# A change to a kernel

A Trainium2 kernel in raw Bass. Each change is traced through the code before it is run; then its result is given, and at the end why.

## The inputs

From the reference program:

~~~python
D_MODEL = 1024
BATCH = 1
SEQ = 256
DEPTH = 1
CTX_LEN = 256
GRID_W = 64
POOL_WINDOWS = (2, 4, 8, 16)
POOL_GROUPS = len(POOL_WINDOWS)
POOL_GROUP_DIM = 128
POOL_WIDTH = POOL_GROUPS * POOL_GROUP_DIM
GLA_HEADS = 4
GLA_DK = D_MODEL // 2
GLA_DV = D_MODEL
GLA_HK = GLA_DK // GLA_HEADS
GLA_HV = GLA_DV // GLA_HEADS
GLA_GATE_RANK = 16
GLA_GATE_NORMALIZER = 16.0
GLA_CHUNK = 64
N_BRANCHES = 2
IN_WIDTHS = (POOL_WIDTH, GLA_DK, GLA_DK, GLA_DV, GLA_DV, N_BRANCHES * D_MODEL, 2 * GLA_GATE_RANK)
IN_SPLITS = tuple(int(s) for s in np.cumsum(IN_WIDTHS)[:-1])
D_IN = int(sum(IN_WIDTHS))
N_GROUPS = 4
EXPERTS_PER_GROUP = 8
N_EXPERTS = N_GROUPS * EXPERTS_PER_GROUP
TOP_K_IN_GROUP = 2
D_EXPERT = D_MODEL // 2
MOD_CHUNKS = 6
EPS = 1e-6
DEPTH_2 = 2
HEAD_DIM = 64
N_MIXERS = 2
MOBA_HEADS = 16
MOBA_BLOCK = 256
MOBA_TOPK = 3
MOBA_Q_CHUNK = 32
DIL_GROUPS = ((128, 1), (512, 4), (2048, 16))
DIL_HEADS_PER_GROUP = 4
DIL_HEADS = DIL_HEADS_PER_GROUP * len(DIL_GROUPS)
def setup_inputs(seed=0):
    out = dict(first_inputs(seed))
    for name, value in second_inputs(seed + 1).items():
        if name != "x":
            out[name + "_2"] = value
    return out
def setup_inputs(seed=0):
    import zlib
    import numpy as np
    out = dict(_drawn_inputs(seed))
    spreads = {}
    factors = {'c_ctx': 3.33,
     'norm1_g': 3.456,
     'gla_a2_f': 3.613,
     'gla_a2_b': 3.747,
     'gla_onorm_g': 6.762,
     'pool_scale': 3.187,
     'router_grp_b': 64.0,
     'router_exp_b': 64.0,
     'norm2_g': 8.0}
    for name, (base, spread) in spreads.items():
        noise = np.random.default_rng([zlib.crc32(name.encode()), seed]).standard_normal(out[name].shape)
        drawn = base * np.exp(spread * noise) if base else spread * noise
        out[name] = jnp.asarray(drawn.astype(out[name].dtype))
    for name, factor in factors.items():
        out[name] = (out[name] * factor).astype(out[name].dtype)
    return out
~~~

## The kernel

This version passes the check below. Parts that the changes do not touch are left out, as marked.

~~~python
import numpy as np
import concourse.bass as bass
from concourse import mybir
from contextlib import ExitStack
P = 128
D = 1024
KT = D // P
T = 256
TT = T // P
CH = 64
NCH = T // CH
NH = 4
HV = 256
DK = NH * P
RANK = 16
POOLG = 4
WINDOWS = (2, 4, 8, 16)
NE, NG, EG = 32, 4, 8
DE = 512
FF = 4096
SLAB = 4096
HD = 64
MOBA_H, DIL_H, DIL_SLOTS = 16, 12, 4
DIL = ((128, 1), (512, 4), (2048, 16))
EPS, LN_EPS = 1e-6, 1e-5
ALPHA = 4.0 ** 0.25
# ... lines 27 to 30 left out
SC_W = 384
# ... lines 32 to 43 left out
        lo = np.clip(t % CH - w // 2, 0, CH)
        hi = np.clip(t % CH + w // 2, 0, CH)
        inside = chunk & (s % CH >= lo) & (s % CH < hi)
        parts[f"pool{g}"] = inside / (hi - lo) - (s == t)
    half = HD // 2
# ... lines 49 to 57 left out
    parts["cos"] = np.tile(np.cos(ang).astype(np.float32).T, (4, 1))
    parts["sin"] = np.tile(np.sin(ang).astype(np.float32).T, (4, 1))
# ... lines 60 to 66 left out
    at, cols, n = {}, [], 0
    for name, a in parts.items():
        a = np.asarray(a, np.float32)
        at[name] = (n, a.shape[1])
# ... lines 71 to 82 left out
CONST_AT, _ = constants()
# ... lines 84 to 92 left out
SETS = ([(h,) for h in range(MOBA_H)], [tuple(j + DIL_SLOTS * g for g in range(3)) for j in range(DIL_SLOTS)])
# ... lines 94 to 100 left out
    order = [("mod", s) for s in range(4)]
# ... lines 102 to 112 left out
def bank_plan():
    order = [("vectors", 0, "V")]
# ... lines 115 to 143 left out
    order += [("rank", 0, "V")]
    order += [("moe", (turn, kind, j), o) for turn in range(TURNS) for kind, j, o in TURN]
    order += [("norm", 3, "A")]
    for l in range(2):
# ... lines 148 to 154 stand in the diff
            if i + 1 < len(sets):
                order += [(f"sc{l}", (i + 1, j), "V") for j in range(len(sets[i]))]
# ... lines 157 to 163 stand in the diff
        order += [("mean", 2 * l + 1, "V"), ("norm", 5 + 2 * l, "A")]
    order += [("out", i, "A") for i in range(4)]
    return order
# ... lines 167 to 176 stand in the diff
    AX = mybir.AxisListType
    ctx = ExitStack()
    with ctx:
        def sem(name):
            return ctx.enter_context(nc.semaphore(name))
        def sb(name, shape):
            return ctx.enter_context(nc.sbuf_tensor(name, shape, F32))
        NC = sum(w for _, w in CONST_AT.values())
        const = sb("const", [P, NC])
        def C(name):
            o, w = CONST_AT[name]
# ... lines 188 to 200 stand in the diff
        RING = 4
        slot = [at(SLAB * i, SLAB) for i in range(RING)]
        xT = at(16 * K1, KT, T)
        hT = at(18 * K1, KT, T)
        sq = at(20 * K1, KT, T)
# ... lines 206 to 237 left out
        ys = at(o_ + 4608, D)
        dslab = [at((30 + 4 * j) * K1, SLAB) for j in range(3)]
        dhid = at(42 * K1, 4, T)
# ... lines 241 to 263 stand in the diff
        lrT = at(36 * K1, 4, T)[0:RANK]
        decay = sb("decay", [P, 2, NH, NCH])
        oss = sb("oss", [P, TT, NH])
# ... lines 267 to 283 left out
        OPENED = 2
        ring = ctx.enter_context(nc.psum_tensor("ring", [P, RB, 512], F32))
        acc = ctx.enter_context(nc.psum_tensor("acc", [P, KT, T], F32))
# ... lines 287 to 289 left out
        masks_in = sem("masks_in")
        landed = [sem(f"slab_landed{i}") for i in range(RING)]
        used = sem("slab_used")
        bank_full = sem("bank_full")
        freed = {"V": sem("bank_freed_by_vector"), "A": sem("bank_freed_by_scalar")}
        d_landed = sem("dense_slabs_landed")
        d_used = sem("dense_expert_used")
        d_full = sem("dense_bank_full")
        d_act = sem("dense_scalar_done")
# ... lines 299 to 305 stand in the diff
        def freed_by(g):
            return freed[OWNER[g]], sum(o == OWNER[g] for o in OWNER[:g + 1])
        def moved(eng, name, i):
            eng.wait_ge(*freed_by(BANK_AT[name, i]))
# ... lines 310 to 314 left out
        def turn_moved(eng, it, kind, j, back=0):
            g = TURN_AT[kind, j]
            o = TURN[g][2]
# ... lines 318 to 323 stand in the diff
            l, i = (0, k) if k < len(SETS[0]) else (1, k - len(SETS[0]))
            return f"pt{l}", (i, len(SETS[l][i]) - 1)
        def slab_freed(n):
            name, s = SLABS[n]
            if name == "moe":
# ... lines 329 to 346 stand in the diff
                bank_use = ({"gla_br": "ygla", "w_o": "mix"}.get(name, name), 2 * s + 1)
            return bank_full, BANK_AT[bank_use] + 1
        def w_in(s):
            return a["w_in"][0][:, 512 * s:512 * s + 512].rearrange("(k p) n -> p k n", p=P)
        def slab_source(name, s):
            if name == "mod":
                return a["w_mod"][0][:, 512 * s:512 * s + 512].rearrange("(k p) n -> p k n", p=P)
            if name == "w_in":
                return w_in(s)
            if name == "pool_br":
                return a["w_pool_br"][0].rearrange("(k p) n -> p k n", p=P)
            if name in ("gla_br", "w_o"):
                w = a["w_gla_br" if name == "gla_br" else "w_o"][0]
                return w[:, 512 * s:512 * s + 512].rearrange("(k p) n -> p k n", p=P)
            l = int(name[-1])
            if name[:-1] == "qkv":
                w = a[("moba", "dil")[l] + "_w_qkv_2"][0]
                return w[:, 512 * s:min(512 * s + 512, w.shape[1])].rearrange("(k p) n -> p k n", p=P)
            if name[:-1] == "proj":
                w = a[("moba", "dil")[l] + "_w_o_2"][0]
                return w[:, 512 * s:512 * s + 512].rearrange("(k p) n -> p k n", p=P)
            if name[:-1] == "ff_in":
                return a["mlp_w_in_2"][l][:, 512 * s:512 * s + 512].rearrange("(k p) n -> p k n", p=P)
            return a["mlp_w_out_2"][l][512 * s:512 * s + 512, :].rearrange("(k p) n -> p k n", p=P)
        def view(n, k, w):
            return slot[n % RING][:, 0:k * w].rearrange("p (k n) -> p k n", k=k)
        block = ctx.enter_context(nc.Block())
        @block.sync
        def _(sp):
# ... lines 376 to 383 left out
            for (name, s), n in SLAB_AT.items():
                if (name, s) == ("qkv0", RING):
                    sp.wait_ge(G["flag_ready"], 1)
                    with sp.If(sp.value_load(flag[0:1, 0:1]) > 0):
                        with sp.Fori(0, NE) as e:
                            sp.wait_ge(d_used, e + 1)
                            for j in range(3):
                                src = expert_source(j, e)
# ... lines 392 to 396 left out
                elif s == RING:
                    with sp.Fori(0, NE // 4 - 1) as it:
                        for j in range(RING, RING + per):
                            what, before = slab_freed(moe0 + j - RING)
                            sp.wait_ge(what, it * len(TURN) + before)
                            src = expert_source(j % 3, it * 4 + j // 3)
# ... lines 403 to 409 left out
        def _(act):
            n_step = [0]
            def link(ins):
                n_step[0] += 1
                ins.then_inc(a_step, 1)
                act.wait_ge(a_step, n_step[0])
            def take(name, i):
                act.wait_ge(bank_full, BANK_AT[name, i] + 1)
                return bank_of(name, i)
# ... lines 419 to 447 left out
            def square(src, k):
                act.activation(sq, src, ACT.Square).then_inc(G["sq_ready"], 1)
# ... lines 450 to 534 left out
            for i in range(4):
                tt, q = divmod(i, 2)
                act.activation(ttok[:, tt, 512 * q:512 * q + 512], take("ttok", i), ACT.Copy).then_inc(freed["A"], 1)
            with act.Fori(0, TURNS) as it:
                def out_of(kind, j, dst, b, func=ACT.Copy):
                    act.wait_ge(bank_full, turn_full(it, kind, j))
# ... lines 541 to 547 left out
            act.wait_ge(G["flag_ready"], 1)
            with act.If(act.value_load(flag[0:1, 0:1]) > 0):
                with act.Fori(0, NE) as e:
                    act.wait_ge(d_full, e * 5 + 1)
                    act.activation(dcomb, d_bank(0)[:, 0:T], ACT.Copy).then_inc(d_act, 1)
# ... lines 553 to 580 stand in the diff
                                   accum_out=ssum[:, k % 2, 1:2]).then_inc(G["exp_ready"], 1)
                exps(0)
# ... lines 583 to 603 stand in the diff
                ins.then_inc(freed["A"], 1)
        NSM = len(SMALLS)
        @block.vector
        def _(dve):
            n_step = [0]
            def link(ins):
                n_step[0] += 1
                ins.then_inc(v_step, 1)
                dve.wait_ge(v_step, n_step[0])
            def take(name, i):
                dve.wait_ge(bank_full, BANK_AT[name, i] + 1)
                return bank_of(name, i)
            dve.memset(scol[:, :, :], 0.0).then_inc(G["scol_zero"], 1)
            dve.memset(oeps[:, 0:1], EPS)
            dve.memset(oeps[:, 1:2], LN_EPS).then_inc(G["eps_ready"], 1)
# ... lines 619 to 621 left out
            def col(name, k, n=1):
                o = COL[name][0] + k
                return cols[:, o:o + n]
# ... lines 625 to 645 left out
            def normed(k, src, dst, scale, shift):
                moved(dve, "norm", k)
                link(dve.reciprocal(std[:, :], std[:, :]))
                link(dve.tensor_tensor(sq, src, std[:, :].unsqueeze(1).to_broadcast([P, KT, T]), ALU.mult))
                for kt in range(KT):
                    if shift is None:
                        ins = dve.tensor_scalar(dst[:, kt, :], sq[:, kt, :], scale(kt), None, ALU.mult)
                    else:
                        ins = dve.tensor_scalar(dst[:, kt, :], sq[:, kt, :], scale(kt), shift(kt), ALU.mult, ALU.add)
                    ins.then_inc(G["h_ready"], 1)
                dve.wait_ge(G["h_ready"], KT * (k + 1))
            normed(0, cT, cT, lambda kt: scale1[:, 1, kt:kt + 1], lambda kt: mod[:, kt, 1:2])
            dve.sem_inc(G["rstd_read"], 1)
# ... lines 659 to 715 left out
                dve.tensor_tensor(v, v, orstd[:, tt, :].unsqueeze(2).to_broadcast([P, NH, HV]), ALU.mult).then_inc(G["on_ready"], 1)
# ... lines 717 to 748 left out
                dve.tensor_tensor(z, z, v, ALU.add).then_inc(G["z_ready"], 1)
# ... lines 750 to 756 left out
            dve.sem_inc(G["resid_ready"], 1)
# ... lines 758 to 773 left out
            dve.tensor_tensor(r4[:, 0, :, :], lgg, bc(r1[:, 0, :], NG), ALU.subtract).then_inc(G["lg_diff"], 1)
# ... lines 775 to 788 left out
            dve.tensor_tensor(r1[:, 5, :], r1[:, 4, :], r1[:, 2, :], ALU.subtract).then_inc(G["lg_diff"], 1)
# ... lines 790 to 817 left out
            dve.tensor_scalar(flag[:, :], n_over[:, 0:1], float(CAP), None, ALU.is_gt).then_inc(G["flag_ready"], 1)
            slot_row = C("slot")
            with dve.Fori(0, TURNS) as it:
# ... lines 821 to 832 left out
                    dve.tensor_copy(dst, b).then_inc(freed["V"], 1)
                out_of("x", 1, xs[:, 4:8, :, :], turn_bank("x", 1).rearrange("p (k j s) -> p k j s", k=4, j=EXPERTS_PER_TURN))
                out_of("w", 1, putT[:, 2:4, :], turn_bank("w", 1).rearrange("p (j t) -> p j t", j=2))
                for j in range(EXPERTS_PER_TURN):
                    out_of("up3", j, h3, turn_bank("up3", j))
                    dve.wait_ge(bank_full, turn_full(it, "t3", j))
                    turn_moved(dve, it, "t1", j)
                    b = turn_bank("t3", j).rearrange("p (k s) -> p k s", k=4)[:, :, 0:SLOTS]
                    dve.tensor_tensor(hidT, s1, b, ALU.mult).then_inc(freed["V"], 1)
                    out_of("down1", j, ys[:, 512:1024], turn_bank("down1", j))
            dve.wait_ge(used, OPENED + NE)
            dve.wait_ge(G["flag_ready"], 1)
            with dve.If(dve.value_load(flag[0:1, 0:1]) > 0):
                dve.sem_inc(d_used, 1)
                with dve.Fori(0, NE) as e:
                    dve.wait_ge(d_used, e + 1)
                    dve.tensor_copy(dcol, over[:, :, bass.ds(e, 1)].to_broadcast([P, TT, P])).then_inc(G["dcol_ready"], 1)
                    for i in range(2):
                        dve.wait_ge(d_act, e * 3 + (2 + i))
                        v = dsilu[:, 2 * i:2 * i + 2, :]
                        dve.tensor_tensor(v, v, dcomb.unsqueeze(1).to_broadcast([P, 2, T]), ALU.mult).then_inc(G["dsilu_scaled"], 1)
                        dve.wait_ge(G["dsilu_scaled"], e * 2 + (i + 1))
                        dve.wait_ge(d_full, e * 5 + (3 + 2 * i))
# ... lines 856 to 888 stand in the diff
                    s_ = sc[:, k % 2, 0:n, :]
                    for j in range(n):
# ... lines 891 to 897 stand in the diff
                    link(dve.tensor_reduce(mx[:, k % 2, 1:2], s_[:, :, P:SC_W], AX.XY, ALU.max))
                    dve.tensor_scalar(mx[:, k % 2, :], mx[:, k % 2, :], -(HD ** -0.5), None, ALU.mult).then_inc(G["max_ready"], 1)
                def probs(i):
                    k = k0 + i
                    n = len(sets[i])
                    s_ = sc[:, k % 2, 0:n, :]
                    dve.wait_ge(G["exp_ready"], k + 1)
# ... lines 905 to 934 stand in the diff
                g = BANK_AT[name, i]
                if g >= RB:
                    pe.wait_ge(*freed_by(g - RB))
                return bank_of(name, i)
            def arrive(name, s, k, w):
                n = SLAB_AT[name, s]
                pe.wait_ge(landed[n % RING], 16 * (n // RING + 1))
                return view(n, k, w)
            def full(ins):
                ins.then_inc(bank_full, 1)
            def done(ins):
                ins.then_inc(used, 1)
            def turn(name, i, src, tt, q):
                b = bank(name, i)
                for j in range(4):
                    kt = 4 * q + j
                    ins = pe.transpose(b[:, j * P:(j + 1) * P], src[:, tt, kt * P:(kt + 1) * P], ident)
                full(ins)
            def fmajor(b, w, x, m0, n, ks=KT):
                for j in range(n):
                    for kt in range(ks):
                        ins = pe.matmul(b[:, j * T:(j + 1) * T], w[:, kt, m0 + j * P:m0 + (j + 1) * P], x[:, kt, :],
                                        start=(kt == 0), stop=(kt == ks - 1))
                return ins
            def tmajor(b, w, x, tt, ks=KT, n=512):
                for kt in range(ks):
                    ins = pe.matmul(b[:, 0:n], x[:, kt, tt * P:(tt + 1) * P], w[:, kt, 0:n], start=(kt == 0), stop=(kt == ks - 1))
                return ins
# ... lines 963 to 972 left out
            def modulate(s):
# ... lines 974 to 977 left out
                for half in range(2):
                    for g in range(4):
                        kt = 4 * half + g
# ... lines 981 to 989 left out
            def norm_sum(name, k, src):
                b = bank(name, k)
                for kt in range(KT):
                    ins = pe.matmul(b[:, 0:T], ones, src[:, kt, :], start=(kt == 0), stop=(kt == KT - 1))
                full(ins)
# ... lines 995 to 1236 left out
            with pe.If(pe.value_load(flag[0:1, 0:1]) > 0):
                with pe.Fori(0, NE) as e:
                    pe.wait_ge(d_landed, e * 48 + 48)
                    pe.wait_ge(G["dcol_ready"], e + 1)
                    w1, w3 = (dslab[j].rearrange("p (k n) -> p k n", k=KT) for j in range(2))
                    w2 = dslab[2].rearrange("p (k n) -> p k n", k=4)
# ... lines 1243 to 1245 left out
                    for i in range(2):
                        if i == 1:
                            pe.wait_ge(d_act, e * 3 + 1)
                        for n, w in ((1 + 2 * i, w1), (2 + 2 * i, w3)):
                            fmajor(d_bank(n), w, hT, 2 * i * P, 2).then_inc(d_full, 1)
                    pe.wait_ge(d_vec, e * 2 + 2)
                    for kt in range(4):
                        for m in range(KT):
# ... lines 1254 to 1286 stand in the diff
                def scores(i):
                    for j, h in enumerate(sets[i]):
                        b = bank(f"sc{l}", (i, j))
                        o = HD * (h % 2)
                        q_, k_ = qk[o:o + HD, h // 2, :], qk[o:o + HD, nt + h // 2, :]
# ... lines 1292 to 1294 left out
                for i in range(len(sets)):
# ... lines 1296 to 1298 left out
                    pe.wait_ge(G["p_ready"], k + 1)
# ... lines 1300 to 1304 left out
                    for j, h in enumerate(sets[i]):
                        moved(pe, f"pt{l}", (i, j))
                        b = bank(f"pv{l}", (i, j))
                        o = HD * (h % 2)
                        hv = slice(h * HD, (h + 1) * HD)
                        pe.matmul(b[o:o + HD, 0:P], vt[:, 0, hv], pT[:, j, 0:P], start=True, stop=True)
# ... lines 1311 to 1344 stand in the diff
                b = bank("out", i)
                for j in range(4):
                    ins = pe.transpose(b[:, j * P:(j + 1) * P], xT[:, 4 * q + j, tt * P:(tt + 1) * P], ident)
# ... lines 1348 to 1365 left out
~~~

## The check

Each version is built for the chip and then run in the instruction-level simulator with its race detector on. The run must end, and the outputs must be finite and agree with the reference within bounds. A version can fail by a data race, a semaphore race, a deadlock, NaN or inf, wrong values, a read of memory that it has not written, or a refusal by the build. The simulator fills memory that was never written with NaN and refuses most reads of bytes that still belong to an earlier tile. The race detector takes semaphore waits and drains, with what follows from them, as order. Queue order serves between TensorE's matmuls and transposes, except in the row-tile case below; on another engine it does not order a compute instruction's write after an earlier compute instruction's read, whatever the distance. It also counts as data races, when nothing orders them, two engines on one PSUM bank and 32-partition quadrant, reads included; two matmuls from different row tiles of one tiling mode into one bank and quadrant; and two Pool instructions in which different Q7 cores both read or both write the same 16 partitions, the cores being counted from each operand's start partition. A wait on an engine's compute instruction covers its earlier compute instructions. Most reads of SBUF or PSUM bytes last written under another tensor's name are refused, padding included.

## Change 1, to the kernel above

~~~diff
--- before.py
+++ after.py
@@ -148,7 +148,7 @@
         nt = 8 if l == 0 else 6
         order += [(f"qk{l}", i, "A") for i in range(nt)]
         order += [(f"rot{l}", i, "V") for i in range(nt)]
-        order += [(f"val{l}", i, "A") for i in range(4)]
+        order += [(f"val{l}", i, "A") for i in range(4 if l == 0 else 3)]
         sets = SETS[l]
         order += [(f"sc{l}", (0, j), "V") for j in range(len(sets[0]))]
         for i in range(len(sets)):
@@ -157,7 +157,7 @@
             for j in range(len(sets[i])):
                 order += [(f"pt{l}", (i, j), "A")]
             for j in range(len(sets[i])):
-                order += [(f"pv{l}", (i, j), "A")]
+                order += [(f"pv{l}", (i, j), "V")]
         order += [(f"proj{l}", i, "V") for i in range(4)]
         order += [("mean", 2 * l, "V"), ("norm", 4 + 2 * l, "A")]
         order += [(f"ff{l}", i, "A") for i in range(FF // 256)]
@@ -167,10 +167,14 @@
 SLAB_AT = slab_plan()
 _ORDER = bank_plan()
 SLABS = list(SLAB_AT)
+HALVES = [(name, s, u) for name, s in SLABS[SLAB_AT["qkv0", 0]:] for u in range(1 if (name, s) == ("qkv1", 4) else 2)]
+HALF_AT = {key: n for n, key in enumerate(HALVES)}
+WB = 2
 BANK_AT = {(name, i): n for n, (name, i, _) in enumerate(_ORDER)}
 OWNER = [o for _, _, o in _ORDER]
 def build(nc, a, out):
     F32 = mybir.dt.float32
+    F32R = mybir.dt.float32r
     U32 = mybir.dt.uint32
     ALU = mybir.AluOpType
     ACT = mybir.ActivationFunctionType
@@ -188,13 +192,15 @@
             return const[:, o:o + w]
         ident, ones = C("ident"), C("ones")
         K1 = 1024
-        ARENA = 45 * K1
-        arena = sb("arena", [P, ARENA])
+        ARENA = 44 * K1 + 9 * SC_W
+        arena_at = -(-nc.sbuf_base // 32) * 32
+        slots_mem = sb("slots", [P, 16 * K1])
+        arena = sb("arena", [P, ARENA - 16 * K1])
         def at(o, *dims):
             n = int(np.prod(dims))
             assert o + n <= ARENA
             names = " ".join(f"x{i}" for i in range(len(dims)))
-            v = arena[:, o:o + n]
+            v = slots_mem[:, o:o + n] if o + n <= 16 * K1 else arena[:, o - 16 * K1:o - 16 * K1 + n]
             if len(dims) == 1:
                 return v
             return v.rearrange(f"p ({names}) -> p {names}", **{f"x{i}": d for i, d in enumerate(dims)})
@@ -241,23 +247,40 @@
         dsilu = at(43 * K1, 4, T)
         dcol = at(44 * K1, TT, P)
         dcomb = at(44 * K1 + 256, T)
-        qk_raw = at(22 * K1, 16, T)
-        qk = at(26 * K1, 16, T)
-        vt = at(30 * K1, TT, D)
-        attT = at(32 * K1, KT, T)
-        sc = at(34 * K1, 2, 3, SC_W)
-        pT = at(37 * K1, 3, SC_W)
-        masks = at(39 * K1, 4, SC_W)
-        hff = at(22 * K1, FF // P, T)
-        w_lr = sb("w_lr", [P, KT, 2 * RANK])
-        w_pool = sb("w_pool", [P, POOLG, P])
-        w_rt = sb("w_rt", [P, KT, NG + NE])
+        def split_at(name, o, *dims):
+            t = nc.alloc_sbuf_tensor_at(name, [P, int(np.prod(dims))], F32R, offset=arena_at + 4 * o)
+            names = " ".join(f"x{i}" for i in range(len(dims)))
+            return t[:, :].rearrange(f"p ({names}) -> p {names}", **{f"x{i}": d for i, d in enumerate(dims)})
+        xhi = split_at("xhi", 18 * K1, KT, T)
+        xlo = split_at("xlo", 22 * K1, KT, T)
+        whi = split_at("whi", 24 * K1, WB, SLAB // 2)
+        wlo = split_at("wlo", 28 * K1, WB, SLAB // 2)
+        qk_raw = at(32 * K1, 16, T)
+        qk = at(36 * K1, 16, T)
+        vt = at(40 * K1, TT, D)
+        atthi = split_at("atthi", 42 * K1, KT, T)
+        attlo = split_at("attlo", 32 * K1, KT, T)
+        pT = at(34 * K1, 3, SC_W)
+        sc = at(44 * K1, 2, 3, SC_W)
+        masks = at(44 * K1 + 6 * SC_W, 3, SC_W)
+        hsq = at(44 * K1, 2, 512)
+        hffhi = split_at("hffhi", 32 * K1, FF // P, T)
+        HLO = 16
+        hfflo_a = split_at("hfflo_a", 40 * K1, HLO, T)
+        hfflo_b = split_at("hfflo_b", 20 * K1, 8, T)
+        hfflo_c = split_at("hfflo_c", 45 * K1, 8, T)
+        def hfflo(i, n=1):
+            t, i = (hfflo_a, i) if i < HLO else (hfflo_b, i - HLO) if i < HLO + 8 else (hfflo_c, i - HLO - 8)
+            return t[:, i:i + n, :]
+        w_pool = at(45 * K1, POOLG, P)
+        w_lr = at(45 * K1 + 512, KT, 2 * RANK)
+        w_rt = at(45 * K1 + 768, KT, NG + NE)
         a2 = at(42 * K1, 2, DK)[0:RANK]
         ab = at(43 * K1, 2, DK)[0:1]
         rb = sb("rb", [1, NG + NE])
         rows = sb("rows", [P, 2, P])
         cols = sb("cols", [P, NVEC + NLN])
-        scol = sb("scol", [P, KT, 32])
+        scol = at(45 * K1 + 1056, KT, 32)
         mod = sb("mod", [P, 6 * KT, 2])
         scale1 = sb("scale1", [P, 3, KT])
         std = sb("std", [P, T])
@@ -299,7 +322,7 @@
         d_vec = sem("dense_hidden_ready")
         v_step = sem("vector_step")
         a_step = sem("scalar_step")
-        names = "chosen_ready flag_ready pick_ready put_ready dcol_ready dsilu_scaled ff_ready scol_zero scol_ready sq_ready rstd_read h_ready ez_ready ostd_ready on_ready z_ready resid_ready lg_diff rexp_ready comb_ready rot_ready max_ready exp_ready p_ready out_stored eps_ready".split()
+        names = "whi_ready split_ready xhi_ready xlo_ready acc_out cen_ready atthi_ready chosen_ready flag_ready pick_ready put_ready dcol_ready dsilu_scaled ff_ready scol_zero scol_ready sq_ready rstd_read h_ready ez_ready ostd_ready on_ready z_ready resid_ready lg_diff rexp_ready comb_ready rot_ready max_ready exp_ready p_ready out_stored eps_ready".split()
         G = {n: sem(n) for n in names}
         def bank_of(name, i):
             return ring[:, BANK_AT[name, i] % RB, :]
@@ -318,6 +341,26 @@
             per = sum(x[2] == o for x in TURN)
             before = sum(x == o for x in OWNER[:m0]) - back * per + sum(x[2] == o for x in TURN[:g + 1])
             eng.wait_ge(freed[o], it * per + before)
+        def finished(h):
+            name, s, u = HALVES[h]
+            l, i = int(name[-1]), 2 * s + u
+            if name[:-1] == "ff_out":
+                return used, OPENED + NE + 2 * (FF // 512) * l + i + 1
+            if name[:-1] == "ff_in":
+                name = f"ff{l}"
+            elif name[:-1] == "qkv":
+                nt = 8 if l == 0 else 6
+                name, i = (f"qk{l}", i) if i < nt else (f"val{l}", i - nt)
+            return bank_full, BANK_AT[name, i] + 1
+        def half_of(h):
+            name, s, u = HALVES[h]
+            src = slab_source(name, s)
+            k, w = src.shape[1], src.shape[2]
+            raw = view(SLAB_AT[name, s], k, w)
+            raw = raw[:, 2 * u:2 * u + 2, :] if name[:-1] == "ff_out" else raw[:, :, 256 * u:256 * u + 256]
+            k, w = raw.shape[1], raw.shape[2]
+            hi, lo = (t[:, h % WB, 0:k * w].rearrange("p (k n) -> p k n", k=k) for t in (whi, wlo))
+            return raw, hi, lo
         def d_bank(n):
             return ring[:, n % RB, :]
         def last_pt(k):
@@ -329,18 +372,13 @@
                 e, j = divmod(s, 3)
                 turn, e = divmod(e, EXPERTS_PER_TURN)
                 return bank_full, BANK_AT["moe", (turn, ("up1", "up3", "down1")[j], e)] + 1
-            if name[:-1] == "ff_out":
-                return used, OPENED + NE + (FF // 512) * int(name[-1]) + s + 1
+            if n >= SLAB_AT["qkv0", 0]:
+                return G["split_ready"], max(h for h, (nm, s_, _) in enumerate(HALVES) if (nm, s_) == (name, s)) + 1
             if name == "w_in":
                 bank_use = {0: ("u", 1), 1: ("qT", 1), 2: ("kc", 1), 3: ("v", 3), 4: ("v", 7), 5: ("g", 1), 6: ("g", 3)}.get(s)
                 bank_use = bank_use or ("gate", 2 * (s - 7) + 1)
             elif name == "mod":
                 bank_use = ("mod_rows", s)
-            elif name[:-1] == "qkv":
-                nt = 8 if name[-1] == "0" else 6
-                bank_use = ("qk" + name[-1], 2 * s + 1) if s < nt // 2 else ("val" + name[-1], 3)
-            elif name[:-1] == "ff_in":
-                bank_use = ("ff" + name[-1], 2 * s + 1)
             elif name == "pool_br":
                 bank_use = ("ypool", 3)
             else:
@@ -553,28 +591,50 @@
                     for i in range(2):
                         act.wait_ge(d_full, e * 5 + (2 + 2 * i))
                         act.activation(dsilu[:, 2 * i:2 * i + 2, :], d_bank(1 + 2 * i).rearrange("p (k t) -> p k t", k=2), ACT.Silu).then_inc(d_act, 1)
-            act.wait_ge(G["resid_ready"], 2)
-            square(xT, 3)
+            def split_hi(h):
+                if h >= len(HALVES):
+                    return
+                name, s, _ = HALVES[h]
+                n = SLAB_AT[name, s]
+                act.wait_ge(landed[n % RING], 16 * (n // RING + 1))
+                if h >= WB:
+                    act.wait_ge(*finished(h - WB))
+                raw, hi, _ = half_of(h)
+                act.activation(hi, raw, ACT.Copy).then_inc(G["whi_ready"], 1)
+            def squares(k, ready):
+                for i in range(4):
+                    ready(i)
+                    act.activation(sq[:, 2 * i:2 * i + 2, :], xT[:, 2 * i:2 * i + 2, :], ACT.Square).then_inc(G["sq_ready"], 1)
+            def x_high(k):
+                for i in range(4):
+                    act.wait_ge(G["h_ready"], KT * k + 2 * i + 2)
+                    act.activation(xhi[:, 2 * i:2 * i + 2, :], xT[:, 2 * i:2 * i + 2, :], ACT.Copy).then_inc(G["xhi_ready"], 1)
+            squares(3, lambda i: act.wait_ge(G["acc_out"], i + 1))
+            for h in range(WB):
+                split_hi(h)
             norm_std(3, 0)
-            act.dma_start(masks, a["masks"]).then_inc(masks_in, 16)
-            hq = [0]
+            x_high(3)
             for l in range(2):
-                nt = 8 if l == 0 else 6
+                nt, nv = (8, 4) if l == 0 else (6, 3)
+                h0 = HALF_AT[f"qkv{l}", 0, 0]
+                if l:
+                    act.wait_ge(*finished(HALF_AT["ff_out0", FF // 512 - 1, 1]))
+                act.dma_start(masks[:, 0:(1, 3)[l], :], a["masks"][:, (0, 1)[l]:(1, 4)[l], :]).then_inc(masks_in, 16)
                 for i in range(nt):
-                    ins = act.activation(qk_raw[:, 2 * i:2 * i + 2, :], take(f"qk{l}", i).rearrange("p (k t) -> p k t", k=2), ACT.Copy)
-                    ins.then_inc(freed["A"], 1)
-                for i in range(4):
-                    tt, s = i // 2, i % 2
-                    w = 512 if l == 0 or s == 0 else 256
-                    ins = act.activation(vt[:, tt, 512 * s:512 * s + w], take(f"val{l}", i)[:, 0:w], ACT.Copy)
-                    ins.then_inc(freed["A"], 1)
+                    b = take(f"qk{l}", i).rearrange("p (k t) -> p k t", k=2)
+                    split_hi(h0 + i + WB)
+                    act.activation(qk_raw[:, 2 * i:2 * i + 2, :], b, ACT.Copy).then_inc(freed["A"], 1)
+                for i in range(nv):
+                    b = take(f"val{l}", i).rearrange("p (a n) -> p a n", a=TT)
+                    if i < nv - WB:
+                        split_hi(h0 + nt + i + WB)
+                    act.activation(vt[:, :, 256 * i:256 * i + 256], b, ACT.Copy).then_inc(freed["A"], 1)
                 sets = SETS[l]
-                m0_ = 0 if l == 0 else len(SETS[0])
+                k0 = 0 if l == 0 else len(SETS[0])
                 def exps(i):
-                    k = m0_ + i
+                    k = k0 + i
                     act.wait_ge(G["max_ready"], k + 1)
-                    n = len(sets[i])
-                    s_ = sc[:, k % 2, 0:n, :]
+                    s_ = sc[:, k % 2, 0:len(sets[i]), :]
                     act.activation(s_[:, :, 0:P], s_[:, :, 0:P], ACT.Exp, scale=HD ** -0.5, bias=mx[:, k % 2, 0:1],
                                    accum_out=ssum[:, k % 2, 0:1])
                     act.activation(s_[:, :, P:SC_W], s_[:, :, P:SC_W], ACT.Exp, scale=HD ** -0.5, bias=mx[:, k % 2, 1:2],
@@ -583,21 +643,41 @@
                 for i in range(len(sets)):
                     if i + 1 < len(sets):
                         exps(i + 1)
+                    if i == 0:
+                        for u in range(WB):
+                            split_hi(h0 + nt + nv + u)
                     for j in range(len(sets[i])):
-                        ins = act.activation(pT[:, j, :], take(f"pt{l}", (i, j))[:, 0:SC_W], ACT.Copy)
-                        ins.then_inc(freed["A"], 1)
+                        act.activation(pT[:, j, :], take(f"pt{l}", (i, j))[:, 0:SC_W], ACT.Copy).then_inc(freed["A"], 1)
                     for j, h in enumerate(sets[i]):
                         o = HD * (h % 2)
                         b = take(f"pv{l}", (i, j))
-                        ins = act.activation(attT[o:o + HD, h // 2, :], b[o:o + HD, 0:T], ACT.Copy)
-                        ins.then_inc(freed["A"], 1)
+                        act.activation(atthi[o:o + HD, h // 2, :], b[o:o + HD, 0:T], ACT.Copy).then_inc(G["atthi_ready"], 1)
+                h1_ = h0 + nt + nv
+                for i in range(4 - WB):
+                    split_hi(h1_ + i + WB)
                 for half in range(2):
-                    moved(act, "mean", 2 * l + half)
-                    square(xT, 0)
+                    def centred_ready(i):
+                        if i < 3:
+                            act.wait_ge(G["cen_ready"], 3 * (2 * l + half) + i + 1)
+                        else:
+                            moved(act, "mean", 2 * l + half)
+                    squares(4 + 2 * l + half, centred_ready)
+                    h_next = HALF_AT[f"ff_in{l}", 0, 0] if half == 0 else HALF_AT.get(("qkv1", 0, 0), 0) if l == 0 else len(HALVES)
+                    for u in range(WB):
+                        split_hi(h_next + u)
                     norm_std(4 + 2 * l + half, 1)
-                    for i in range(FF // 256 if half == 0 else 0):
-                        b = take(f"ff{l}", i).rearrange("p (k t) -> p k t", k=2)
-                        act.activation(hff[:, 2 * i:2 * i + 2, :], b, ACT.Relu).then_inc(freed["A"], 1)
+                    if (l, half) != (1, 1):
+                        x_high(4 + 2 * l + half)
+                    if half == 0:
+                        hf = HALF_AT[f"ff_in{l}", 0, 0]
+                        for i in range(FF // 256):
+                            b = take(f"ff{l}", i)
+                            split_hi(hf + i + WB)
+                            if i >= 2:
+                                act.wait_ge(G["ff_ready"], (FF // 256) * l + i - 1)
+                            act.activation(hsq[:, i % 2, :], b, ACT.Relu).then_inc(freed["A"], 1)
+                        for i in range(FF // 256 - WB):
+                            split_hi(hf + FF // 256 + i + WB)
             for i in range(4):
                 tt, q = divmod(i, 2)
                 ins = act.activation(xtok[:, tt, 512 * q:512 * q + 512], take("out", i), ACT.Copy)
@@ -856,33 +936,77 @@
                         b = d_bank(2 + 2 * i).rearrange("p (k t) -> p k t", k=2)
                         dve.tensor_tensor(dhid[:, 2 * i:2 * i + 2, :], v, b, ALU.mult).then_inc(d_vec, 1)
                 dve.wait_ge(d_used, NE + 1)
-            for kt in range(KT):
-                ins = dve.scalar_tensor_tensor(xT[:, kt, :], acc[:, kt, :], mod[:, 5 * KT + kt, 0:1], xT[:, kt, :], ALU.mult, ALU.add)
-            ins.then_inc(G["resid_ready"], 1)
-            dve.wait_ge(G["resid_ready"], 2)
-            normed(3, xT, xT, lambda kt: col("final_norm_g", kt), None)
+            for i in range(4):
+                for kt in (2 * i, 2 * i + 1):
+                    ins = dve.scalar_tensor_tensor(xT[:, kt, :], acc[:, kt, :], mod[:, 5 * KT + kt, 0:1], xT[:, kt, :], ALU.mult, ALU.add)
+                ins.then_inc(G["acc_out"], 1)
+            def split_lo(h):
+                if h >= len(HALVES):
+                    return
+                raw, hi, lo = half_of(h)
+                dve.wait_ge(G["whi_ready"], h + 1)
+                dve.tensor_tensor(lo, raw, hi.bitcast(F32), ALU.subtract).then_inc(G["split_ready"], 1)
+            def normed_pairs(k, scale, shift, split=True):
+                moved(dve, "norm", k)
+                link(dve.reciprocal(std[:, :], std[:, :]))
+                def product(i):
+                    v = slice(2 * i, 2 * i + 2)
+                    dve.tensor_tensor(sq[:, v, :], xT[:, v, :], std[:, :].unsqueeze(1).to_broadcast([P, 2, T]), ALU.mult).then_inc(v_step, 1)
+                    n_step[0] += 1
+                    return n_step[0]
+                def affine(i, step):
+                    dve.wait_ge(v_step, step)
+                    for kt in (2 * i, 2 * i + 1):
+                        if shift is None:
+                            ins = dve.tensor_scalar(xT[:, kt, :], sq[:, kt, :], scale(kt), None, ALU.mult)
+                        else:
+                            ins = dve.tensor_scalar(xT[:, kt, :], sq[:, kt, :], scale(kt), shift(kt), ALU.mult, ALU.add)
+                        ins.then_inc(G["h_ready"], 1)
+                def low(i):
+                    dve.wait_ge(G["xhi_ready"], 4 * (k - 3) + i + 1)
+                    v = slice(2 * i, 2 * i + 2)
+                    dve.tensor_tensor(xlo[:, v, :], xT[:, v, :], xhi[:, v, :].bitcast(F32), ALU.subtract).then_inc(G["xlo_ready"], 1)
+                steps = [product(0), product(1)]
+                for i in range(4):
+                    affine(i, steps[i])
+                    if i + 2 < 4:
+                        steps.append(product(i + 2))
+                    if split and i >= 2:
+                        low(i - 2)
+                if split:
+                    low(2)
+                    low(3)
+                dve.wait_ge(G["h_ready"], KT * (k + 1))
+            for h in range(WB):
+                split_lo(h)
+            normed_pairs(3, lambda kt: col("final_norm_g", kt), None)
             def centred(k):
-                b = take("mean", k)[:, 0:T].unsqueeze(1).to_broadcast([P, KT, T])
-                ins = dve.scalar_tensor_tensor(xT, b, -1.0 / D, xT, ALU.mult, ALU.add)
+                b = take("mean", k)[:, 0:T].unsqueeze(1).to_broadcast([P, 2, T])
+                for i in range(4):
+                    v = xT[:, 2 * i:2 * i + 2, :]
+                    ins = dve.scalar_tensor_tensor(v, b, -1.0 / D, v, ALU.mult, ALU.add)
+                    if i < 3:
+                        ins.then_inc(G["cen_ready"], 1)
                 ins.then_inc(freed["V"], 1)
             for l in range(2):
-                nt = 8 if l == 0 else 6
-                ntile = 2 * nt
-                moved(dve, f"qk{l}", nt - 1)
-                ct = C("cos").unsqueeze(1)
-                st = C("sin").unsqueeze(1)
+                nt, nv = (8, 4) if l == 0 else (6, 3)
+                h0 = HALF_AT[f"qkv{l}", 0, 0]
+                ct, st = (C(n).unsqueeze(1).to_broadcast([P, 2, T]) for n in ("cos", "sin"))
+                for i in range(nt):
+                    split_lo(h0 + i + WB)
+                for i in range(nv - WB):
+                    split_lo(h0 + nt + i + WB)
                 for i in range(nt):
                     b = take(f"rot{l}", i).rearrange("p (k t) -> p k t", k=2)
                     r_, q_ = qk_raw[:, 2 * i:2 * i + 2, :], qk[:, 2 * i:2 * i + 2, :]
-                    dve.tensor_tensor(r_, r_, ct.to_broadcast([P, 2, T]), ALU.mult)
-                    ins = dve.tensor_tensor(q_, b, st.to_broadcast([P, 2, T]), ALU.mult)
+                    dve.tensor_tensor(r_, r_, ct, ALU.mult)
+                    ins = dve.tensor_tensor(q_, b, st, ALU.mult)
                     ins.then_inc(freed["V"], 1)
                     moved(dve, f"rot{l}", i)
                     dve.tensor_tensor(q_, q_, r_, ALU.add).then_inc(G["rot_ready"], 1)
                 sets = SETS[l]
                 k0 = 0 if l == 0 else len(SETS[0])
-                if l == 0:
-                    dve.wait_ge(masks_in, 16)
+                dve.wait_ge(masks_in, 16 * (l + 1))
                 def maxes(i):
                     k = k0 + i
                     n = len(sets[i])
@@ -891,7 +1015,7 @@
                         b = take(f"sc{l}", (i, j))[:, 0:SC_W]
                         if k >= 2 and j == 0:
                             moved(dve, *last_pt(k - 2))
-                        ins = dve.tensor_tensor(s_[:, j, :], b, masks[:, 0 if l == 0 else 1 + j, :], ALU.add)
+                        ins = dve.tensor_tensor(s_[:, j, :], b, masks[:, j, :], ALU.add)
                         ins.then_inc(freed["V"], 1)
                     moved(dve, f"sc{l}", (i, n - 1))
                     dve.tensor_reduce(mx[:, k % 2, 0:1], s_[:, :, 0:P], AX.XY, ALU.max)
@@ -905,30 +1029,60 @@
                     link(dve.reciprocal(rsum[:, k % 2, :], ssum[:, k % 2, :]))
                     dve.tensor_scalar(s_[:, :, 0:P], s_[:, :, 0:P], rsum[:, k % 2, 0:1], None, ALU.mult)
                     dve.tensor_scalar(s_[:, :, P:SC_W], s_[:, :, P:SC_W], rsum[:, k % 2, 1:2], None, ALU.mult).then_inc(G["p_ready"], 1)
+                def outputs(i):
+                    for j, h in enumerate(sets[i]):
+                        o = HD * (h % 2)
+                        b = take(f"pv{l}", (i, j))
+                        dve.wait_ge(G["atthi_ready"], (0 if l == 0 else MOBA_H) + len(sets[0]) * i + j + 1)
+                        v = slice(o, o + HD)
+                        dve.tensor_tensor(attlo[v, h // 2, :], b[v, 0:T], atthi[v, h // 2, :].bitcast(F32), ALU.subtract).then_inc(freed["V"], 1)
                 maxes(0)
                 for i in range(len(sets)):
                     if i + 1 < len(sets):
                         maxes(i + 1)
+                    if i == 0:
+                        for u in range(WB):
+                            split_lo(h0 + nt + nv + u)
                     probs(i)
+                    if i:
+                        outputs(i - 1)
+                outputs(len(sets) - 1)
+                h1_ = h0 + nt + nv
                 for i in range(4):
                     b = take(f"proj{l}", i).rearrange("p (k t) -> p k t", k=2)
+                    if i < 4 - WB:
+                        split_lo(h1_ + i + WB)
                     v = xT[:, 2 * i:2 * i + 2, :]
                     ins = dve.scalar_tensor_tensor(v, v, ALPHA, b, ALU.mult, ALU.add)
                     ins.then_inc(freed["V"], 1)
                 moved(dve, f"proj{l}", 3)
-                dve.sem_inc(G["resid_ready"], 1)
                 centred(2 * l)
-                normed(4 + 2 * l, xT, xT, lambda kt: col("ln_mix_g_2", KT * l + kt), lambda kt: col("ln_mix_b_2", KT * l + kt))
+                hf = HALF_AT[f"ff_in{l}", 0, 0]
+                for u in range(WB):
+                    split_lo(hf + u)
+                normed_pairs(4 + 2 * l, lambda kt: col("ln_mix_g_2", KT * l + kt), lambda kt: col("ln_mix_b_2", KT * l + kt))
                 for i in range(FF // 256):
+                    split_lo(hf + i + WB)
                     moved(dve, f"ff{l}", i)
-                    v = hff[:, 2 * i:2 * i + 2, :]
-                    dve.tensor_tensor(v, v, v, ALU.mult).then_inc(G["ff_ready"], 1)
-                dve.wait_ge(*slab_freed(SLAB_AT[f"ff_out{l}", FF // 512 - 1]))
-                ins = dve.scalar_tensor_tensor(xT, xT, ALPHA, acc[:, :, :], ALU.mult, ALU.add)
-                ins.then_inc(G["resid_ready"], 1)
-                dve.wait_ge(G["resid_ready"], 4 + 2 * l)
+                    v = hsq[:, i % 2, :]
+                    v3 = v.rearrange("p (k t) -> p k t", k=2)
+                    link(dve.tensor_tensor(v, v, v, ALU.mult))
+                    hi = hffhi[:, 2 * i:2 * i + 2, :]
+                    link(dve.tensor_copy(hi, v3))
+                    dve.tensor_tensor(hfflo(2 * i, 2), v3, hi.bitcast(F32), ALU.subtract).then_inc(G["ff_ready"], 1)
+                for i in range(FF // 256 - WB):
+                    split_lo(hf + FF // 256 + i + WB)
+                dve.wait_ge(*finished(HALF_AT[f"ff_out{l}", FF // 512 - 1, 1]))
+                for i in range(4):
+                    v = slice(2 * i, 2 * i + 2)
+                    ins = dve.scalar_tensor_tensor(xT[:, v, :], xT[:, v, :], ALPHA, acc[:, v, :], ALU.mult, ALU.add)
+                    ins.then_inc(G["acc_out"], 1)
+                dve.wait_ge(G["acc_out"], 4 * (l + 2))
                 centred(2 * l + 1)
-                normed(5 + 2 * l, xT, xT, lambda kt: col("ln_mlp_g_2", KT * l + kt), lambda kt: col("ln_mlp_b_2", KT * l + kt))
+                if l == 0:
+                    for u in range(WB):
+                        split_lo(HALF_AT["qkv1", 0, 0] + u)
+                normed_pairs(5 + 2 * l, lambda kt: col("ln_mlp_g_2", KT * l + kt), lambda kt: col("ln_mlp_b_2", KT * l + kt), split=(l == 0))
         @block.tensor
         def _(pe):
             def bank(name, i):
@@ -1254,33 +1408,57 @@
                             ins = pe.matmul(acc[:, m, :], w2[:, kt, m * P:(m + 1) * P], dhid[:, kt, :], start=False, stop=True,
                                             skip_group_check=True)
                     ins.then_inc(d_used, 1)
-            pe.wait_ge(G["sq_ready"], 4)
-            norm_sum("norm", 3, sq)
+            def sum_pairs(name, k, src, ready):
+                b = bank(name, k)
+                for kt in range(KT):
+                    if kt % 2 == 0:
+                        ready(kt // 2)
+                    ins = pe.matmul(b[:, 0:T], ones, src[:, kt, :], start=(kt == 0), stop=(kt == KT - 1))
+                full(ins)
+            def squares_ready(k):
+                return lambda i: pe.wait_ge(G["sq_ready"], 3 + 4 * (k - 3) + i + 1)
+            def x_ready(k):
+                return lambda kt: pe.wait_ge(G["xlo_ready"], 4 * (k - 3) + kt // 2 + 1)
+            def three(o, whi_, wlo_, xhi_, xlo_, first, last):
+                pe.matmul(o, whi_, xhi_, start=first, stop=False)
+                pe.matmul(o, whi_, xlo_, start=False, stop=False)
+                return pe.matmul(o, wlo_, xhi_, start=False, stop=last)
+            def weights(h):
+                pe.wait_ge(G["split_ready"], h + 1)
+                return half_of(h)[1:]
+            def f_half(b, h, hi, lo, ks=KT, ready=None):
+                wh, wl = weights(h)
+                for j in range(2):
+                    for kt in range(ks):
+                        if ready and j == 0 and kt % 2 == 0:
+                            ready(kt)
+                        m = slice(j * P, (j + 1) * P)
+                        ins = three(b[:, j * T:(j + 1) * T], wh[:, kt, m], wl[:, kt, m], hi[:, kt, :], lo[:, kt, :], kt == 0, kt == ks - 1)
+                full(ins)
+            sum_pairs("norm", 3, sq, squares_ready(3))
             for l in range(2):
-                nt = 8 if l == 0 else 6
-                heads = MOBA_H if l == 0 else DIL_H
-                pe.wait_ge(G["h_ready"], (4 + 2 * l) * KT)
-                tile_at = 0
-                for s in range(nt // 2):
-                    w = arrive(f"qkv{l}", s, KT, 512)
-                    for i in range(2):
-                        ins = fmajor(bank(f"qk{l}", 2 * s + i), w, xT, 2 * i * P, 2)
-                        full(ins)
+                nt, nv = (8, 4) if l == 0 else (6, 3)
+                h0 = HALF_AT[f"qkv{l}", 0, 0]
+                for i in range(nt):
+                    f_half(bank(f"qk{l}", i), h0 + i, xhi, xlo, ready=x_ready(3 + 2 * l) if i == 0 else None)
+                for i in range(nv):
+                    wh, wl = weights(h0 + nt + i)
+                    b = bank(f"val{l}", i)
+                    for tt in range(TT):
+                        t_ = slice(tt * P, (tt + 1) * P)
+                        for kt in range(KT):
+                            o = b[:, tt * 256:tt * 256 + 256]
+                            pe.matmul(o, xhi[:, kt, t_], wh[:, kt, :], start=(kt == 0), stop=False)
+                            pe.matmul(o, xhi[:, kt, t_], wl[:, kt, :], start=False, stop=False)
+                            ins = pe.matmul(o, xlo[:, kt, t_], wh[:, kt, :], start=False, stop=(kt == KT - 1))
+                    full(ins)
                 moved(pe, f"qk{l}", nt - 1)
                 for i in range(nt):
                     b = bank(f"rot{l}", i)
                     for j in range(2):
                         ins = pe.matmul(b[:, j * T:(j + 1) * T], C("rot"), qk_raw[:, 2 * i + j, :], start=True, stop=True)
                     full(ins)
-                vs = nt // 2
-                w2 = 512 if l == 0 else 256
-                wa = arrive(f"qkv{l}", vs, KT, 512)
-                wb = arrive(f"qkv{l}", vs + 1, KT, w2)
-                for tt in range(TT):
-                    full(tmajor(bank(f"val{l}", 2 * tt), wa, xT, tt))
-                    ins = tmajor(bank(f"val{l}", 2 * tt + 1), wb, xT, tt, n=w2)
-                    full(ins)
-                moved(pe, f"val{l}", 3)
+                moved(pe, f"val{l}", nv - 1)
                 pe.wait_ge(G["rot_ready"], nt if l == 0 else 8 + nt)
                 sets = SETS[l]
                 k0 = 0 if l == 0 else len(SETS[0])
@@ -1311,34 +1489,30 @@
                         pe.matmul(b[o:o + HD, P:T], vt[:, 0, hv], pT[:, j, P:2 * P], start=True, stop=False)
                         full(pe.matmul(b[o:o + HD, P:T], vt[:, 1, hv], pT[:, j, 2 * P:3 * P], start=False, stop=True))
                 moved(pe, f"pv{l}", (len(sets) - 1, len(sets[-1]) - 1))
-                ks = heads * HD // P
-                for s in range(2):
-                    w = arrive(f"proj{l}", s, ks, 512)
-                    for i in range(2):
-                        ins = fmajor(bank(f"proj{l}", 2 * s + i), w, attT, 2 * i * P, 2, ks=ks)
-                        full(ins)
-                pe.wait_ge(G["resid_ready"], 3 + 2 * l)
-                norm_sum("mean", 2 * l, xT)
-                pe.wait_ge(G["sq_ready"], 5 + 2 * l)
-                norm_sum("norm", 4 + 2 * l, sq)
-                pe.wait_ge(G["h_ready"], (5 + 2 * l) * KT)
-                for s in range(FF // 512):
-                    w = arrive(f"ff_in{l}", s, KT, 512)
-                    for i in range(2):
-                        ins = fmajor(bank(f"ff{l}", 2 * s + i), w, xT, 2 * i * P, 2)
-                        full(ins)
-                for s in range(FF // 512):
-                    w = arrive(f"ff_out{l}", s, 4, D)
-                    pe.wait_ge(G["ff_ready"], (FF // 256) * l + 2 * s + 2)
-                    for kt in range(4):
+                ks = (MOBA_H, DIL_H)[l] * HD // P
+                h1_ = h0 + nt + nv
+                for i in range(4):
+                    f_half(bank(f"proj{l}", i), h1_ + i, atthi, attlo, ks=ks)
+                sum_pairs("mean", 2 * l, xT, lambda i: moved(pe, f"proj{l}", i))
+                sum_pairs("norm", 4 + 2 * l, sq, squares_ready(4 + 2 * l))
+                hf = HALF_AT[f"ff_in{l}", 0, 0]
+                for i in range(FF // 256):
+                    f_half(bank(f"ff{l}", i), hf + i, xhi, xlo, ready=x_ready(4 + 2 * l) if i == 0 else None)
+                ho = HALF_AT[f"ff_out{l}", 0, 0]
+                for i in range(FF // 256):
+                    wh, wl = weights(ho + i)
+                    pe.wait_ge(G["ff_ready"], (FF // 256) * l + i + 1)
+                    for k in range(2):
+                        kt = 2 * i + k
+                        hi, lo = hffhi[:, kt, :], hfflo(kt)[:, 0, :]
                         for m in range(KT):
-                            ins = pe.matmul(acc[:, m, :], w[:, kt, m * P:(m + 1) * P], hff[:, 4 * s + kt, :],
-                                            start=(s == 0 and kt == 0 and m % 2 == 0), stop=(s == FF // 512 - 1 and kt == 3), skip_group_check=True)
+                            o, c = acc[:, m, :], slice(m * P, (m + 1) * P)
+                            pe.matmul(o, wh[:, k, c], hi, start=(kt == 0 and m % 2 == 0), stop=False, skip_group_check=True)
+                            pe.matmul(o, wh[:, k, c], lo, start=False, stop=False, skip_group_check=True)
+                            ins = pe.matmul(o, wl[:, k, c], hi, start=False, stop=(kt == FF // P - 1), skip_group_check=True)
                     done(ins)
-                pe.wait_ge(G["resid_ready"], 4 + 2 * l)
-                norm_sum("mean", 2 * l + 1, xT)
-                pe.wait_ge(G["sq_ready"], 6 + 2 * l)
-                norm_sum("norm", 5 + 2 * l, sq)
+                sum_pairs("mean", 2 * l + 1, xT, lambda i: pe.wait_ge(G["acc_out"], 4 * (l + 1) + i + 1))
+                sum_pairs("norm", 5 + 2 * l, sq, squares_ready(5 + 2 * l))
             pe.wait_ge(G["h_ready"], 8 * KT)
             for i in range(4):
                 tt, q = divmod(i, 2)
~~~

### Trace

1. The hunks in order.
- Bank plan: `val1` shrinks to 3 entries, and `pv` changes owner from "A" to "V".
- Tables: `HALVES`, `HALF_AT`, `WB = 2`, F32R.
- Memory: the arena is cut into `slots` and `arena` and grown to 44*K1 + 9*SC_W floats. F32R tensors (`xhi`, `whi`, `hffhi` and others) are laid over it by offset. `w_pool`, `w_lr`, `w_rt` and `scol` move inside.
- Semaphores: `whi_ready`, `split_ready`, `xhi_ready`, `xlo_ready`, `acc_out`, `cen_ready`, `atthi_ready`.
- Helpers `finished` and `half_of`; `slab_freed` returns `split_ready` from `qkv0` on.
- Scalar: `split_hi`, paired squares, `x_high`, masks loaded per layer, `atthi` evacuation, `hsq`.
- Vector: `split_lo`, `normed_pairs`, `outputs`, the squared hidden layer split into high and low.
- Tensor: three matmuls per product over halves, sums in pairs.

2. Does the arena hold every view? ARENA = 45056 + 3456 = 48512 floats. `sc` covers 45056..47360 and `masks` 47360..48512. `hfflo_c` covers 46080..48128. `w_pool` is 46080..46592, `w_lr` ..46848, `w_rt` 46848..47136, `scol` 47136..47392. All lie inside. Growth is 9728 bytes, less 5248 bytes of moved buffers, or 4480 net. Several allocations are in omitted lines, so the total cannot be formed.

3. Are overlaid bytes read under another name? `xhi` is written by `x_high`, `xlo` by `low`, `whi`/`wlo` by `split_hi`/`split_lo`, and `hffhi`/`hfflo` by the vector loop, each before the tensor engine reads it under the same name. `hfflo_b` at 20*K1 lies over `sq`, which `squares(5 + 2 * l, ...)` rewrites before it is read again, after the `acc_out` waits. `sc` and the second masks are rewritten after `hfflo_c`; the scalar queue first waits `finished(HALF_AT["ff_out0", FF // 512 - 1, 1])`. This closes.

4. Do the halves match the banks? `qkv0` has 6 slabs, 12 halves: 8 `qk` and 4 `val`. `qkv1` is 2304 wide: slabs 0..4, the last with one half, so 9: 6 `qk` and 3 `val`, which matches `range(4 if l == 0 else 3)`. `ff_out` counts 16 `done` per layer, matching `2 * (FF // 512) * l + i + 1`. The order of the omitted `slab_plan` is taken as qkv, proj, ff_in, ff_out.

5. Can `whi`/`wlo` be overwritten early? For h >= 2, `act.wait_ge(*finished(h - WB))` waits for the matmuls that read half h-2, and `whi_ready` passes that order to vector's `lo` write. In the first loop, after `take(f"qk{l}", i)`, `split_hi(h0 + i + WB)` waits on the very bank just taken. Slot reuse waits `split_ready`, which follows both readers. No race and no cycle here.

6. Do the paired norms race? `affine(i, steps[i])` waits for product i before overwriting `xT`. `low(i)` waits `xhi_ready` 4*(k-3)+i+1, incremented after `h_ready` KT*k+2i+2. Vector posts that `h_ready` in `affine(i)`, before `low(i)`. `cen_ready` gives 3 per centring, and the fourth piece signals through `freed["V"]`. This closes.

7. Does the new owner of `pv` keep `freed["V"]` in plan order? `freed_by(g)` returns `freed[OWNER[g]], sum(o == OWNER[g] for o in OWNER[:g + 1])`, so the nth increment by vector must belong to the nth "V" entry of the plan. The plan puts `sc` (0), then in each trip `sc` (i+1), `pt` (i), `pv` (i). For l = 0 each set has one head. Let B be the V count before `sc0` (0,0). The "V" entries run: sc 0 = B+1, sc 1 = B+2, pv 0 = B+3, sc 2 = B+4, pv 1 = B+5, sc 3 = B+6.

8. Vector's execution order comes from its loop: `maxes(0)`; then each trip `maxes(i + 1)`, `probs(i)`, and `if i: outputs(i - 1)`. Trip 0 runs maxes(0), maxes(1), probs(0), with no `outputs`. Trip 1 starts with maxes(2); then come probs(1) and only then outputs(0). So the actual increments run sc 0, sc 1, sc 2, pv 0. This disagrees with the plan at the third increment.

9. Is that only a miscount, or does a wait stop on it? Inside `maxes(i)` stands `moved(dve, f"sc{l}", (i, n - 1))`, a wait by vector itself.
- i = 0: needs B+1, has B+1, passes.
- i = 1: needs B+2, has B+2, passes.
- i = 2: needs B+4. The add into `s_` has raised the count to B+3. The missing increment is the one in `outputs(0)`: `dve.tensor_tensor(attlo[v, h // 2, :], ... ).then_inc(freed["V"], 1)`, which comes later on the same queue.

Vector therefore waits for its own later instruction.

10. Could another engine supply the increment? `freed["V"]` is raised by vector's evacuations; scalar raises `freed["A"]`. The scalar engine now raises `atthi_ready` after its read of `pv`, where it formerly raised `freed["A"]`. Could the count already be one ahead? Before layer 0's scores the printed changes leave the V entries in order: `rot` is taken in order, and `val` is an "A" entry. The old `pv` was an "A" entry, so the old wait for sc 2 was B+3 and closed. Nothing printed adds one.

11. Does execution reach maxes(2)? The tensor engine issues sc 0, sc 1, waits `p_ready`, then pt 0, pv 0 and sc 2. The ring likely has four banks, as `acc` takes 8 KiB of the 16 KiB of PSUM that the Trainium skill gives per partition. `maxes(2)` also waits `last_pt(0)`, which scalar frees after `take("pt0", (0, 0))`. Scalar needs `exps(1)`, on max_ready 2, and two `split_hi` calls before that. So vector gets to the wait at B+4 and stays there. The tensor engine then stops at `p_ready` for k = 1, and scalar at `max_ready` 3. The cycle is on every schedule.

12. Remaining places. The mask DMAs share `masks_in` at 16 and 32, and the second is issued long after vector's first wait. `hsq` reuse waits `ff_ready` 16*l + i - 1, which is raised by trip i-2. Scalar and vector reads of one `pv` bank are ordered by `atthi_ready`. These close. Had vector passed, sc 3 would reuse pv 0's bank on count B+3, which sc 2's release supplies, but that point is not reached.

13. Weighing: the memory overlays and the split pipeline hold as far as printed. The owner change for `pv`, together with `outputs` delayed by one trip, makes vector wait at `maxes(2)` of layer 0 for B+4 with only B+3 possible. This is certain on every schedule and comes before any output. The forecast is a deadlock; what remains uncertain is the unformed space total and the unseen lines.

Verdict before the run: it deadlocks (chance of passing: 3 in 100).

### Result

The version deadlocked.

~~~text
DeadlockException: Deadlock detected!
simulate(): machine quiescent with 52 timeline(s) still parked — deadlock:
  core 0 I-2055: parked on SemWait { wait: SyncWait { sync_type: semaphore, id: 119, ant_name: Some("whi_ready"), wait_mode: sem_ge_imm, wait_value: Some(11), wait_reg: None }, receive_overhead_ns: 7 }
  core 0 I-270: parked on SemWait { wait: SyncWait { sync_type: semaphore, id: 120, ant_name: Some("split_ready"), wait_mode: sem_ge_imm, wait_value: Some(12), wait_reg: None }, receive_overhead_ns: 0 }
  core 0 I-5078: parked on SemWait { wait: SyncWait { sync_type: semaphore, id: 110, ant_name: Some("bank_freed_by_vector"), wait_mode: sem_ge_imm, wait_value: Some(200), wait_reg: None }, receive_overhead_ns: 29 }
[cut]
~~~

## Trying a fix

The cut message shows `whi_ready` 11, `split_ready` 12 and `bank_freed_by_vector` 200 awaited. Value 11 is vector's `split_lo(10)`, before every `rot0`. Scalar raises it only after `take("val0", 0)`. The tensor engine now issues `val` before `rot`, but the plan still lists `rot` first. With four ring banks (likely), `bank("val0", 0)` waits for `rot0` 4, not yet issued; 200 likely is that count. The moved `val` loop set this off. The plan must follow issue order; moving the loop back would leave vector's early `split_lo` calls blocking `rot`. Steps 7 to 9 found the same slip, hidden behind this one: `outputs(i - 1)` must precede `maxes(i + 1)`, which also releases the `pv1` banks that later `sc1` banks need.

~~~diff
--- before.py
+++ after.py
@@ -148,6 +148,6 @@
         nt = 8 if l == 0 else 6
         order += [(f"qk{l}", i, "A") for i in range(nt)]
+        order += [(f"val{l}", i, "A") for i in range(4 if l == 0 else 3)]
         order += [(f"rot{l}", i, "V") for i in range(nt)]
-        order += [(f"val{l}", i, "A") for i in range(4 if l == 0 else 3)]
         sets = SETS[l]
         order += [(f"sc{l}", (0, j), "V") for j in range(len(sets[0]))]
@@ -1039,4 +1039,6 @@
                 maxes(0)
                 for i in range(len(sets)):
+                    if i:
+                        outputs(i - 1)
                     if i + 1 < len(sets):
                         maxes(i + 1)
@@ -1045,6 +1047,4 @@
                             split_lo(h0 + nt + nv + u)
                     probs(i)
-                    if i:
-                        outputs(i - 1)
                 outputs(len(sets) - 1)
                 h1_ = h0 + nt + nv
~~~

`val` banks now wait on `qk` releases and `rot` banks on `val` releases, both available in time. Vector's increments run sc 0, sc 1, pv 0, sc 2, as the plan lists them. `outputs(i - 1)` needs only scalar's previous trip, so no new cycle appears, and layer 1 closes with three heads per set. The semaphore counts and storage stay the same size. The risk is a race or a wrong value later in the layers, which no run has reached. Chance of passing: 84 in 100.

The patched version passed the check.

The run confirms that the patched version ends with correct outputs; it was not run on a chip. The patch cures the fault and keeps the change. It gives up delaying `outputs(i - 1)` past `maxes(i + 1)` and `probs(i)`. No run tested either hunk alone, so only the count in steps 7 to 9, not a run, shows that the second is needed. "`rot` banks on `val` releases" is too wide: `rot1` 0 waits for `qk1` 5, and `rot` entries from the fifth on wait for earlier ones. `RB` stands in a left-out line, so the four ring banks are inferred. `acc` leaves room for at most four, and with any number from one to four `val0` 0 waits for a `rot0` entry, so the cause does not rest on the exact number.

## Why change 1 failed

The rule comes from the code: bank waits count in plan order, so the tensor engine must fill the banks, and each owner free its own, in that order. Before the change, plan and issue order both had `rot` first, and `pv` was freed by scalar, so the delayed `outputs` did not exist. A chip would hang too, since these are ordinary semaphore waits.

The trace in hindsight. The outcome was reached by a wrong cause. No step decided the reported fault: step 1 passed over `val` moving ahead of `rot` on the tensor engine.

Step 5, "No race and no cycle here", is false: `split_hi(10)` follows `take("val0", 0)`, whose bank needs a later `rot`. Step 11, "So vector gets to the wait at B+4 and stays there", is false: vector stops before any `rot` or score. Its next claims, that the tensor engine stops at `p_ready` and scalar at `max_ready` 3, fall with it: they stop at `val0` entry 0. No score is issued, so "The cycle is on every schedule" is false too. Step 13 is false where it says that the split pipeline holds and that the stop is at `maxes(2)`.

Steps 7 to 9 recount correctly (B+4 needed, B+3 possible), but they describe a second deadlock, which no run showed; the patched version lacks it. Step 4 rested on the left-out `slab_plan`. The passing run settles the doubt over space and overlays in the simulator.

To carry over. When a change reorders work on the engine that fills a planned bank ring, or changes which engine frees a bank, compare the plan's order with each engine's issue order from the first trip, earliest section first, including the entry RB places back.
